# A change to a kernel

A Trainium2 kernel in Tile. Each change is traced through the code before it is run; then its result is given, and at the end why.

## The inputs

From the reference program:

~~~python
D_MODEL = 2048
BATCH = 1
SEQ = 256
DEPTH = 1
PLE_DIM = 256
D_FF = 5632
RET_HEADS = 8
RET_DK = 128
RET_DV = 256
RET_CHUNK = 128
RET_THETA = 10000.0
ATT_HEADS = 16
ATT_KV_HEADS = 4
ATT_DH = 64
WINDOW = 128
ATT_BLOCK = 128
ROPE_THETA = 500000.0
ROPE_DIMS = ATT_DH // 4
LN_EPS = 1e-5
GN_EPS = 1e-5
RET_QK = RET_HEADS * RET_DK
RET_V = RET_HEADS * RET_DV
ATT_Q = ATT_HEADS * ATT_DH
ATT_KV = ATT_KV_HEADS * ATT_DH
IN_SIZES = (RET_QK, RET_QK, RET_V, RET_V, ATT_Q, ATT_KV, ATT_KV, D_MODEL, D_MODEL)
D_IN = sum(IN_SIZES)
SPLIT_POINTS = tuple(int(v) for v in np.cumsum(IN_SIZES)[:-1])
kernel_name = "hybrid_retention_swa_sink_macaron_deepnorm"
_drawn_inputs = setup_inputs
def setup_inputs(seed: int = 0) -> dict:
    key = jax.random.key(seed)
    ks = jax.random.split(key, 20)
    f32 = jnp.float32
    beta = (8.0 * DEPTH) ** -0.25
    def nrm(k, shape, scale):
        return jax.random.normal(k, shape, f32) * scale
    x = jax.random.normal(ks[0], (BATCH, SEQ, D_MODEL), f32)
    p = jax.random.normal(ks[1], (DEPTH, BATCH, SEQ, PLE_DIM), f32)
    offset = jax.random.randint(ks[2], (BATCH, 1), 0, 4096, dtype=jnp.int32)
    positions = offset + jnp.arange(SEQ, dtype=jnp.int32)[None, :]
    ln_g = 1.0 + nrm(ks[3], (DEPTH, 4, D_MODEL), 0.02)
    ln_b = nrm(ks[4], (DEPTH, 4, D_MODEL), 0.02)
    w_ffn1_gu = nrm(ks[5], (DEPTH, D_MODEL, 2 * D_FF), D_MODEL ** -0.5)
    w_ffn1_down = nrm(ks[6], (DEPTH, D_FF, D_MODEL), beta * D_FF ** -0.5)
    w_in = nrm(ks[7], (DEPTH, D_MODEL, D_IN), D_MODEL ** -0.5)
    ret_gn_g = 1.0 + nrm(ks[8], (DEPTH, RET_V), 0.02)
    att_sinks = nrm(ks[9], (DEPTH, ATT_HEADS), 1.0)
    w_ret_out = nrm(ks[10], (DEPTH, RET_V, D_MODEL), RET_V ** -0.5)
    w_att_out = nrm(ks[11], (DEPTH, ATT_Q, D_MODEL), ATT_Q ** -0.5)
    w_mix_out = nrm(ks[12], (DEPTH, D_MODEL, D_MODEL), beta * D_MODEL ** -0.5)
    w_ffn2_gu = nrm(ks[13], (DEPTH, D_MODEL, 2 * D_FF), D_MODEL ** -0.5)
    w_ffn2_down = nrm(ks[14], (DEPTH, D_FF, D_MODEL), beta * D_FF ** -0.5)
    w_ple_gate = nrm(ks[15], (DEPTH, D_MODEL, D_MODEL), D_MODEL ** -0.5)
    w_ple_proj = nrm(ks[16], (DEPTH, PLE_DIM, D_MODEL), beta * PLE_DIM ** -0.5)
    return {"x": x, "p": p, "positions": positions, "ln_g": ln_g, "ln_b": ln_b,
            "w_ffn1_gu": w_ffn1_gu, "w_ffn1_down": w_ffn1_down, "w_in": w_in,
            "ret_gn_g": ret_gn_g, "att_sinks": att_sinks, "w_ret_out": w_ret_out,
            "w_att_out": w_att_out, "w_mix_out": w_mix_out, "w_ffn2_gu": w_ffn2_gu,
            "w_ffn2_down": w_ffn2_down, "w_ple_gate": w_ple_gate, "w_ple_proj": w_ple_proj}
def setup_inputs(seed=0):
    import zlib
    import numpy as np
    out = dict(_drawn_inputs(seed))
    spreads = {}
    factors = {}
    for name, (base, spread) in spreads.items():
        noise = np.random.default_rng([zlib.crc32(name.encode()), seed]).standard_normal(out[name].shape)
        drawn = base * np.exp(spread * noise) if base else spread * noise
        out[name] = __import__('jax').numpy.asarray(drawn.astype(out[name].dtype))
    for name, factor in factors.items():
        out[name] = (out[name] * factor).astype(out[name].dtype)
    return out
~~~

## The kernel

This version passes the check below. Parts that the changes do not touch are left out, as marked.

~~~python
from contextlib import ExitStack
import concourse.bass as bass
import concourse.tile as tile
from concourse import mybir
from concourse._compat import with_exitstack
from concourse.masks import make_identity
F32 = mybir.dt.float32
F32R = mybir.dt.float32r
I32 = mybir.dt.int32
AF = mybir.ActivationFunctionType
ALU = mybir.AluOpType
PSUM = bass.MemoryType.PSUM
P = 128
S = 256
D = 2048
FF = 5632
HR, DK, DV = 8, 128, 256
HA, HKV, DH = 16, 4, 64
WINDOW = 128
ALPHA = 2.0**0.25
LN_EPS = 1e-5
GN_EPS = 1e-5
KD = D // P
KF = FF // P
HELD_MIX = 4
FRONT = 6
WARM = 19
BUSY = 12, 2
FRONT_PAIRS = 3
# ... lines 30 to 35 stand in the diff
BIG = 3.0e38
MAGIC = 12582912.0
INV_2PI = 0.15915494309189535
TWO_PI = (6.283203125, -1.7814338207244873e-05, -3.4824552130885422e-09, 2.489120021209601e-13)
@with_exitstack
def layer(ctx: ExitStack, tc: tile.TileContext, io):
    nc = tc.nc
    sync, act, dve, pool, pe = nc.sync, nc.scalar, nc.vector, nc.gpsimd, nc.tensor
    const = ctx.enter_context(tc.tile_pool(name="const", bufs=1))
    big = ctx.enter_context(tc.tile_pool(name="big", bufs=1))
    slots = ctx.enter_context(tc.tile_pool(name="slots", bufs=SLOTS))
    small = ctx.enter_context(tc.tile_pool(name="small", bufs=3))
    dram = ctx.enter_context(tc.tile_pool(name="dram", bufs=1, space=bass.MemoryType.DRAM))
    psum = ctx.enter_context(tc.tile_pool(name="psum", bufs=8, space=PSUM))
    def bank(name):
        return psum.tile([P, 512], F32, tag="ps", name=name)
    def banks(name):
        return [bank(name + str(j)) for j in range(2)]
    def slot(shape, dt, name):
        return slots.tile(shape, dt, tag="slot", name=name)
    def half(name):
        return slot([P, 2, 256], F32, name)
    plan = []
    def chunk_of(key):
        name, at = key[0], key[1:]
        if name.endswith("_gu"):
            j, gu, c = at
            w = io[name][2 * j : 2 * j + 2, gu, c // 2, :, c % 2 * 2 : c % 2 * 2 + 2, :]
            return w.rearrange("g p k n -> p g (k n)")
        if name[-1] == "2":
            j, c = at
            w = io[name[:-1]][j : j + 2, c // 2, :, c % 2 * 2 : c % 2 * 2 + 2, :]
            return w.rearrange("g p k n -> p g (k n)")
        return io[name][at]
    def split(dst_hi, dst_lo, src, lo_engine=None):
        act.copy(dst_hi, src)
        (lo_engine or dve).tensor_tensor(dst_lo, src, dst_hi, ALU.subtract)
    class Chunk:
        def __init__(self, key, pieces=1, queue=None):
            src = chunk_of(key)
            self.key, self.paired = key, key[0].endswith("_gu") or key[0][-1] == "2"
            self.name = "_".join(map(str, key))
            self.raw = slot(list(src.shape), F32, "r" + self.name)
            n = src.shape[2] // pieces
            self.parts = [slice(j * n, j * n + n) for j in range(pieces)]
            for at in self.parts:
                (queue or sync).dma_start(self.raw[:, :, at], src[:, :, at])
        def make_hi(self):
            self.hi, self.lo = (slot(list(self.raw.shape), F32R, w + self.name) for w in "hl")
        def make_part(self, at):
            split(self.hi[:, :, at], self.lo[:, :, at], self.raw[:, :, at])
        def make(self):
            self.make_hi()
            split(self.hi, self.lo, self.raw)
        def of(self, v, kk):
            if self.paired:
                return v.rearrange("p g (k n) -> p g k n", k=2)[:, :, kk, :]
            return v[:, kk, :]
        def columns(self, kk):
            return self.of(self.hi, kk), self.of(self.lo, kk)
    class Single:
        loads, makes, keeps, time = 1, 2, 2, 12
        def __init__(self, key):
            self.key = key
        def load(self, **how):
            self.chunk = Chunk(self.key, **how)
        def make(self):
            self.chunk.make()
    class Seven:
        loads, makes, keeps, time = 2, 6, 7, 21
        def __init__(self, key, other):
            self.key, self.other = key, other
        def load(self):
            self.a, self.b = Chunk(self.key), Chunk(self.other)
        def make(self):
            a, b = self.a, self.b
            nm = a.name
            b11, b21, b12, b22 = a.of(a.raw, 0), a.of(a.raw, 1), b.of(b.raw, 0), b.of(b.raw, 1)
            u, v = (slot([P, 2, 512], F32, w + nm) for w in "uv")
            def shaped(x):
# ... lines 116 to 134 left out
        loads, makes, keeps, time = 6, 3, 7, 21
# ... lines 136 to 192 left out
    def fill(must=False):
        while True:
# ... lines 195 to 203 left out
            first = loaded[0] if loaded else plan[0] if plan else None
            queued += sum(u.time for u in loaded)
            if plan and queued < room["far"] and plan[0].loads + first.makes <= left:
# ... lines 207 to 228 left out
        room.update(slots=n, ahead=ahead, far=far)
# ... lines 230 to 270 left out
    def features_out(groups, n_k, rhs, before=None):
# ... lines 272 to 276 left out
    class Sum:
        def __init__(self, ap, n):
            self.ap, self.n, self.left = ap, n, n
        def add(self, left, right):
# ... lines 281 to 284 left out
            first = self.left == self.n
            self.left -= 1
            pe.matmul(o, al, bh, start=first, stop=False)
# ... lines 288 to 295 left out
    def tokens_out(key, n_k, lhs, ps, n=512, before=None):
# ... lines 297 to 309 left out
    def block(name, units, keys, lhs, forms, sums, fold, before=None):
        sevens = [p for kind, p in units if kind != "P"]
        if sevens:
            p1, p6, p7, q5 = (Sum(bank(f"{name}s{j}"), len(sevens)) for j in range(4))
        for j, (kind, p) in enumerate(units):
# ... lines 315 to 332 left out
            if p == sevens[-1]:
# ... lines 334 to 338 left out
            if p == sevens[-1]:
# ... lines 340 to 360 left out
    def units_of(order, sevens, ahead=()):
        sevens, ahead = list(sevens), list(ahead)
        plain = [p for p in range(KD // 2) if p not in sevens + ahead]
        of = {"S": sevens, "D": ahead, "P": plain}
        return [(kind, of[kind].pop(0)) for kind in order]
# ... lines 366 to 383 left out
    def paired_out(key, n_k, lhs, ps, before=None):
# ... lines 385 to 473 left out
        at = slice(k0 % 8 * P, (k0 % 8 + nk) * P)
# ... lines 475 to 477 left out
        at = slice(k0 % 8 * P, (k0 % 8 + nk) * P)
# ... lines 479 to 483 left out
        ps = bank(f"lnps{i}{t}{k0}").rearrange("p (a b) -> p a b", a=4)[:, :nk]
# ... lines 485 to 493 left out
    class Norm:
# ... lines 495 to 518 left out
        def more(self, t, c):
            ln_normal(self.y, t, *self.mvr[t], *self.vectors, 4 * c, 4)
        def turn(self, t, c):
            args = self.y, t, self.i, self.new
            if c < 3 and (t, c + 1) != self.put_off:
                self.more(t, c + 1)
# ... lines 525 to 530 left out
        def follow(self, n, events):
            while events and events[0][0] == n:
# ... lines 533 to 537 left out
                elif what == "more":
                    self.more(*self.put_off)
# ... lines 540 to 564 left out
        def first(self, steps, lhs, sums, events):
# ... lines 566 to 595 left out
            raw, pt = p_raws.pop(), slot([P, 2, 512], F32R, "pt")
            split(pt[:, :, :S], pt[:, :, S:], raw)
            p_parts.append(pt)
    def put_by(blks, between):
        pt = p_parts.pop()
        lhs = lambda k: (pt[:, k, :S], pt[:, k, S:])
        done_blks = []
        for j, blk in enumerate(blks):
            u = take(("w_pp", blk, 0))
            ps = banks(f"pp{blk}")
            sums = [Sum(b, 2) for b in ps]
            for t in range(2):
                tokens_chunk(u.chunk, 0, lhs, sums, (t,))
                if t:
                    done(u)
                between(2 * j + t + 1)
            done_blks.append((blk, ps))
        for blk, ps in done_blks:
            v = slot([P, 2, 512], F32, f"pps{blk}")
            for t in range(2):
                act.copy(v[:, t], ps[t])
            pp[blk] = dram.tile([P, 2, 512], F32, name=f"ppd{blk}")
            sync.dma_start(pp[blk], v)
    ident = const.tile([P, P], F32, name="ident")
    make_identity(nc, ident)
    cst = const.tile([P, 6], F32, name="cst")
    newton = cst[:, 4:6]
    mask = const.tile([P, 384], F32, name="mask")
    gn = const.tile([P, KD], F32, name="gn")
    sink = const.tile([P, HA], F32, name="sink")
    trig = {}
    few = const.tile([P, 3], F32, name="few")
    warm = few[:, 0:1]
    roots = {LN_EPS: few[:, 1:2], 4 * LN_EPS: few[:, 2:3]}
    ht = big.tile([P, KD, 512], F32R, tag="ht", name="xt")
    def load_constants():
        act.dma_start(cst, io["cst"])
        act.dma_start(mask, io["mask"])
        act.dma_start(gn, io["gn"])
        act.dma_start(sink, io["att_sinks"].broadcast_to([P, HA]))
    x_columns = [
        io["x"][0, :, c * 512 : (c + 1) * 512].rearrange("(t p) n -> p t n", t=2) for c in range(4)
    ]
    rows = {i: [dram.tile([P, 2, 512], F32, name=f"y{i}{c}") for c in range(4)] for i in range(2)}
    def rotary_table(nm):
        inv, sgn = (0, 2) if nm == "r" else (1, 3)
        pos_i = slot([P, S], I32, "pos_i" + nm)
        act.dma_start(pos_i, io["positions"].broadcast_to([P, S]))
        pos = slot([P, S], F32, "pos" + nm)
        yield
        dve.tensor_copy(pos, pos_i)
        table = slot([P, 2, S], F32, "trig" + nm)
        cos, sin = trig[nm] = table[:, 0, :], table[:, 1, :]
        w = slot([P, 4, S], F32, "rot" + nm)
        ang, n, na, nb = (w[:, j, :] for j in range(4))
        dve.tensor_scalar(ang, pos, cst[:, inv : inv + 1], None, ALU.mult)
        dve.tensor_scalar(n, ang, INV_2PI, MAGIC, ALU.mult, ALU.add)
        dve.tensor_scalar(n, n, MAGIC, None, ALU.subtract)
        dve.tensor_scalar(na, n, 1.0 / 2048.0, MAGIC, ALU.mult, ALU.add)
        dve.tensor_scalar(na, na, MAGIC, 2048.0, ALU.subtract, ALU.mult)
        dve.tensor_tensor(nb, n, na, ALU.subtract)
        yield
        for who, j in ((na, 0), (nb, 0), (na, 1), (nb, 1), (na, 2), (nb, 2), (na, 3)):
            dve.scalar_tensor_tensor(ang, who, -TWO_PI[j], ang, ALU.mult, ALU.add)
            if who is nb:
                yield
        yield
        dve.tensor_scalar(n, ang, 3.1415925, -3.1415925, ALU.min, ALU.max)
        yield
        act.activation(nb, n, AF.Sin)
        yield
        dve.tensor_scalar(sin, nb, cst[:, sgn : sgn + 1], None, ALU.mult)
        dve.tensor_scalar(na, ang, 1.5707963267948966, None, ALU.add)
        dve.tensor_scalar(n, na, 3.141592653589793, -6.283185307179586, ALU.is_gt, ALU.mult)
        dve.tensor_tensor(na, na, n, ALU.add)
        dve.tensor_scalar(na, na, 3.1415925, -3.1415925, ALU.min, ALU.max)
        yield
        act.activation(cos, na, AF.Sin)
        yield
    def gu_units(name, j):
# ... lines 676 to 690 stand in the diff
        )
        while sevens or plain:
            for kind, of in (("S", sevens), ("P", plain)):
                if of:
                    first.append((kind, of.pop(0)))
        plain = [p for p in range(KF // 2) if p // 2 not in SEVEN_DOWN]
        second = [("P", p) for p in plain[:2]]
        rest = plain[2:]
        for g in SEVEN_DOWN:
            for e in range(2):
                second += [("S", 2 * g + e), ("P", rest.pop(0))]
        return first, second + [("P", p) for p in rest[:-n_held]], rest[-n_held:]
    def down_keys(name, b):
        return lambda n, p: (name + "_down", 2 * b + n, p)
# ... lines 705 to 711 stand in the diff
    def ffn(name, i, ht, norm, keep, residual, keepers, away):
        if i == 0:
            slots_for_weights(9)
        rhs = lambda k: (ht[:, k, :S], ht[:, k, S:])
        raws = []
        made = {}
        def forms(p):
            return made[p // 2](p % 2)
        def turned(j, v):
            raw = slot([P, 4, S], F32, f"{name}a{j}")
            raws.append(raw)
            ps = banks(f"{name}t{j}")
            for k in range(4):
                for t in range(2):
                    at = slice(k % 2 * S + t * P, k % 2 * S + t * P + P)
                    pe.transpose(ps[k // 2][:, at], v[:, t, k * P : (k + 1) * P], ident)
            for h in range(2):
                act.copy(raw[:, 2 * h : 2 * h + 2], ps[h].rearrange("p (b n) -> p b n", b=2))
        acts = {}
        def convert(g):
            hi, lo = (slot([P, 4, S], F32R, f"{name}a{w}{g}") for w in "hl")
            split(hi, lo, raws[g])
            acts[g] = hi, lo
        for j in range(KF // 4):
            pg, pu = banks(f"{name}g{j}"), banks(f"{name}u{j}")
            units = gu_units(name, j)
            n_of = {(0, 0): KD, (0, 1): KD, (1, 0): KD, (1, 1): KD}
            for kind, p in units:
                if kind != "P":
                    for at in ((0, 0), (0, 1), (1, 0)):
                        n_of[at] -= 1
                    n_of[1, 1] -= 2
            sums = [[Sum((pg, pu)[n][t], n_of[t, n]) for n in range(2)] for t in range(2)]
            got = []
            if norm is not None and j == 0:
                front, units = units[:FRONT_PAIRS], units[FRONT_PAIRS:]
                steps = [(gu_keys(name, 0)(n, p), 2 * p, n) for _, p in front for n in range(2)]
                norm.first(steps, rhs, sums, (
                    (3, (1, 0)), (5, "more"), (5, (1, 1)), (7, (0, 2)), (8, (1, 2)), (9, (0, 3)), (10, (1, 3)), (10, "go"),
                ))
                slots_for_weights(24)
            def before(u, j=j, offset=KD // 2 - len(units)):
                u += offset
                if j == 0 and norm is None and u % 2 == 0:
                    first_chunk(u // 2)
                    if u == 6:
                        slots_for_weights(24)
                    if u == 2:
                        load_constants()
                if j == 0 and u == 7:
                    for g in sorted({p // 2 for p in SEVEN}):
                        hi, lo = (slot([P, 8, P], F32R, f"{name}f{w}{g}") for w in "hl")
                        made[g] = seven_forms(keep[g], hi, lo)
                    if name == "f2":
                        g = AHEAD[1][0] // 2
                        made[g] = forms_of([ht[:, 4 * g : 4 * g + 4, :]], f"{name}f{g}")
                if name == "f2" and j in AHEAD and u == 0:
                    slots_for_weights(AHEAD_SLOTS - j)
                if j == KF // 4 - 1 and u in (4, 6):
                    convert(u // 2 - 2)
            block(f"{name}{j}", units, gu_keys(name, j), rhs, forms, sums, lambda *a: got.extend(seven_common(*a)), before)
            if got:
                g, v = got
                for x, ps in ((g, pg), (v, pu)):
                    for t in range(2):
                        dve.tensor_tensor(x[:, t], x[:, t], ps[t], ALU.add)
                act.activation(g, g, AF.Silu)
                dve.tensor_tensor(v, g, v, ALU.mult)
            else:
                v = slot([P, 2, 512], F32, f"{name}v{j}")
                for t in range(2):
                    act.activation(v[:, t], pg[t], AF.Silu)
                for t in range(2):
                    dve.tensor_tensor(v[:, t], v[:, t], pu[t], ALU.mult)
            later(2, lambda j=j, v=v: turned(j, v))
        stats = small.tile([P, 2, 4, 6], F32, tag="stats", name=name + "st", bufs=1)
        def others(n, ahead=45):
            slots_for_weights(SLOTS - 4 - n - (2 if lazy else 0), ahead, max(90, ahead + 12))
        lhs = lambda k: tuple(a[:, k % 4, :] for a in acts[k // 4])
# ... lines 791 to 797 stand in the diff
            n_of[b] = {(t, n): KF - (2 * s if t and n else s) for t in range(2) for n in range(2)}
        def fold(b):
            def f(*a):
                e, w = seven_common(*a)
                for x, v in ((y[2 * b], e), (y[2 * b + 1], w)):
                    dve.scalar_tensor_tensor(x, x, 2.0 * ALPHA, v, ALU.mult, ALU.add)
            return f
        def before_unit(u):
            if u == 0 and name == "f1":
                lazy.append(rotary_table("r"))
            g = u // 2 + 2
            others(2 * KF // 4 - max(0, KF // 4 - 1 - g) + (2 if u >= 10 else 0))
            if u % 2 == 0:
                if 2 <= u < 2 + 2 * len(SEVEN_DOWN):
                    at = u // 2 - 1
                    made[SEVEN_DOWN[at]] = seven_forms(raws[SEVEN_DOWN[at]], space[:, 2 * at], space[:, 2 * at + 1])
                if g < KF // 4:
                    convert(g)
            if u in (11, 12):
                y[u - 11] = load_columns(residual, u - 11, name + "y")
        pn = [banks(f"{name}d{n}") for n in range(2)]
        sums = [[Sum(pn[n][t], n_of[0][t, n]) for n in range(2)] for t in range(2)]
        block(f"{name}d0", first, down_keys(name, 0), lhs, forms, sums, fold(0), before_unit)
        for n in range(2):
            for t in range(2):
                dve.tensor_tensor(y[n][:, t], y[n][:, t], pn[n][t], ALU.add)
        for n in range(2):
            block_stats(stats, y, n)
        last_ahead = 136
        last = {}
        for at, (kind, p) in enumerate(second + [("P", p) for p in held]):
            last[p // 2] = at
        def before_unit(u):
            others(2 * sum(at >= u for at in last.values()) + (4 if u < 12 else 9), 45 if u < len(second) - 5 else last_ahead)
            if u in (11, 12):
                y[u - 9] = load_columns(residual, u - 9, name + "y")
            if u == 13:
                load_for_norm(i)
            if u == len(second) - 1:
                make_for_norm()
                quiet(i < 2)
        pt_ = [banks(f"{name}e{t}") for t in range(2)]
        sums = [[Sum(pt_[t][n], n_of[1][t, n]) for n in range(2)] for t in range(2)]
        block(f"{name}d1", second, down_keys(name, 1), lhs, forms, sums, fold(1), before_unit)
        slots_for_weights(27, last_ahead, last_ahead + 24)
        steps = [(down_keys(name, 1)(n, p), 2 * p, n) for n in range(2) for p in held]
        def combine(sl, p):
            dve.tensor_tensor(sl, sl, p, ALU.add)
        norm = Norm((2, 3), sums, combine, y, stats, i, 4 * LN_EPS, keepers, away, (0, 3))
        if i < 2:
            events = ((8, (0, 0)), (10, (0, 1)), (11, (0, 2)), (12, "make"), (12, "make"), (12, "sums"))
            norm.run(steps, lhs, events, (0, 1), 4)
        else:
            norm.run(steps, lhs, ((9, (0, 0)), (11, (0, 1))))
        return norm
    def joined(ps, name, dst=None):
        lo = half(name + "lo")
        v = half(name + "v") if dst is None else dst
        for f in range(2):
            act.copy(lo[:, f], ps[f][:, S:])
            dve.tensor_tensor(v[:, f], ps[f][:, :S], lo[:, f], ALU.add)
        return v
    def rotate(ps, name, dst, cos, sin, shuffle):
        q = joined(ps, name)
        qs = half(name + "sh")
        dve.stream_shuffle(qs, q, shuffle)
        c, s = (v[:, None, :].broadcast_to([P, 2, S]) for v in (cos, sin))
        dve.tensor_tensor(q, q, c, ALU.mult)
        dve.tensor_tensor(qs, qs, s, ALU.mult)
        dve.tensor_tensor(dst, q, qs, ALU.add)
    SH_R = [(i + 16) % 32 for i in range(32)]
    SH_A = [i + 8 if i < 8 else i - 8 if i < 16 else i for i in range(32)]
    GATE_UNITS = units_of("PPSSPSSP", (0, 1, 2, 3))
    RET_UNITS = units_of("PPPSPSPP", (0, 1))
    gate_keys = lambda b: lambda n, p: ("w_in_f2", 29 + 4 * b + 2 * n, p)
    ret_keys = lambda b: lambda n, p: ("w_ret2", 4 * b + 2 * n, p)
    def plan_mixers():
        plan_tokens(("w_rv", 0), KD)
        for grp in range(8):
            plan_features([("w_in_f", grp)], KD)
# ... lines 878 to 899 left out
    def mixers(ht, norm, residual, keepers, away):
# ... lines 901 to 914 left out
        ps = banks("rv0")
        sums = [[Sum(ps[t], KD)] for t in range(2)]
        norm.first([(("w_rv", 0, c), 2 * c, 0) for c in range(FRONT)], rhs, sums, (
            (5, (1, 0)), (6, (1, 1)), (8, (1, 2)), (8, "more"), (9, (1, 3)), (10, (0, 3)), (10, "go"),
# ... lines 919 to 926 left out
        ahead = [(gu_keys("f2", j)(0, p), gu_keys("f2", j)(1, p)) for j in AHEAD for p in AHEAD[j]]
# ... lines 928 to 1046 left out
        ps = banks("av")
# ... lines 1048 to 1140 left out
        at = [[] for _ in range(40)]
# ... lines 1142 to 1223 left out
        ps = banks("mo3")
        sums = [[Sum(ps[t], KD)] for t in range(2)]
        make_for_norm()
        first = KD // 2 - HELD_MIX
        slots_for_weights(26, 136, 160)
        for c in range(first):
# ... lines 1230 to 1233 left out
        steps = [(("w_mix", 3, c), 2 * c, 0) for c in range(first, KD // 2)]
# ... lines 1235 to 1237 left out
    def embedding(ht, norm, y):
        stats = small.tile([P, 2, 4, 6], F32, tag="stats", name="plst", bufs=1)
        def finish(blk, ps, sg, t, pieces=1):
# ... lines 1241 to 1312 left out
        for blk in range(4):
# ... lines 1314 to 1317 left out
            if blk == 0:
# ... lines 1319 to 1321 left out
                norm.first(steps, lhs, [[s] for s in sums], (
                    (1, (0, 2)), (1, "sums"), (5, (1, 0)), (6, (1, 1)), (7, (1, 2)), (7, "more"), (8, (1, 3)),
# ... lines 1324 to 1365 left out
    def load_x_chunk(c):
# ... lines 1367 to 1373 left out
        for at in parts:
# ... lines 1375 to 1381 left out
        first, second = (u.chunk for u in ready)
        split_x(c, parts[0])
        first.make_part(first.parts[0])
        split_x(c, parts[1])
        first.make_part(first.parts[1])
        for at in second.parts:
            second.make_part(at)
# ... lines 1389 to 1393 left out
        ps = bank("warm")
        for _ in range(WARM):
            pe.transpose(ps[:, :P], ident, ident)
    with tc.manual_schedule():
# ... lines 1398 to 1401 left out
        plan_ffn("f1")
# ... lines 1403 to 1405 left out
        plan_ffn("f2")
        for blk in range(4):
            plan_tokens(("w_pg", blk), KD)
        kept = sorted({p // 2 for p in SEVEN})
        warm_up()
        norm = ffn("f1", 0, ht, None, x_parts, x_columns, (), rows[0])
        norm = mixers(norm.new, norm, rows[0], kept, rows[1])
        norm = ffn("f2", 2, norm.new, norm, norm.keep, rows[1], (), None)
        embedding(norm.new, norm, norm.y)
        assert not (plan or loaded or ready or side or lazy) and not room["used"]
def kernel(**inputs):
# ... lines 1417 to 1438 left out
    order = lane // 32 * 16 + lane % 16 + 64 * half_of
    rq, rk = (w.reshape(D, HR, DK)[:, :, order].reshape(D, HR * DK) for w in (rq, rk))
# ... lines 1441 to 1500 left out
~~~

## The check

Each version is built for the chip and then run in the instruction-level simulator with its race detector on. The run must end, and the outputs must be finite and agree with the reference within bounds. A version can fail by a data race, a semaphore race, a deadlock, NaN or inf, wrong values, a read of memory that it has not written, or a refusal by the build. The simulator fills memory that was never written with NaN and refuses most reads of bytes that still belong to an earlier tile. Tile gives a tile its slot at its first write; tiles of one tag take their slots in the order in which the code first writes them, while other ready work may be reordered; a deadlock over slots is found when the kernel is built. The race detector takes semaphore waits and drains, with what follows from them, as order. Queue order serves between TensorE's matmuls and transposes, except in the row-tile case below; on another engine it does not order a compute instruction's write after an earlier compute instruction's read, whatever the distance. It also counts as data races, when nothing orders them, two engines on one PSUM bank and 32-partition quadrant, reads included; two matmuls from different row tiles of one tiling mode into one bank and quadrant; and two Pool instructions in which different Q7 cores both read or both write the same 16 partitions, the cores being counted from each operand's start partition. A wait on an engine's compute instruction covers its earlier compute instructions. Most reads of SBUF or PSUM bytes last written under another tensor's name are refused, padding included.

## Change 1, to the kernel above

~~~diff
--- before.py
+++ after.py
@@ -30,6 +30,7 @@
 HELD_PAIRS = 2, 3
 SLOTS = 46
 SEVEN = (0, 1, 2, 3)
+MORE = {"f1": (3, 7), "f2": (3, 7, 9)}
 AHEAD = {1: (4, 5), 2: (4,), 3: (4, 5), 4: (4,), 5: (4, 5), 7: (4, 5)}
 AHEAD_SLOTS = 32
 SEVEN_DOWN = (6, 7, 8, 9)
@@ -676,15 +677,18 @@
         if j == 0:
             return [("P", p) for p in range(KD // 2)]
         if name == "f2" and j in AHEAD:
-            return units_of(*(("PPSDSDSP", SEVEN[:3]) if j % 2 else ("PPSSDSSP", SEVEN)), AHEAD[j])
-        order = "PPSSPSSP" if j % 2 == 0 else "PPSPSPSP"
+            order = ("PSDSSDSP" if j in MORE[name] else "PPSDSDSP") if j % 2 else "PPSSDSSP"
+            return units_of(order, SEVEN[: order.count("S")], AHEAD[j])
+        order = "PPSSPSSP" if j % 2 == 0 or j in MORE[name] else "PPSPSPSP"
         return units_of(order, SEVEN[: order.count("S")])
     def gu_keys(name, j):
         return lambda n, p: (name + "_gu", j, n, p)
-    def down_units(n_held):
+    def down_units(n_held, more):
         first = [("P", p) for p in range(2 * SEVEN_DOWN[0])]
         g = SEVEN_DOWN[0]
         sevens = [2 * h for h in SEVEN_DOWN[:3]] + [2 * SEVEN_DOWN[2] + 1, 2 * SEVEN_DOWN[3]]
+        if more:
+            sevens.append(2 * SEVEN_DOWN[3] + 1)
         plain = [p for p in range(2 * g, KF // 2) if p not in sevens]
         plain = [p for p in plain if p < 2 * SEVEN_DOWN[2]] + sorted(
             (p for p in plain if p >= 2 * SEVEN_DOWN[2]), key=lambda p: p < 2 * SEVEN_DOWN[3] + 2
@@ -705,7 +709,7 @@
     def plan_ffn(name):
         for j in range(KF // 4):
             block_units(gu_units(name, j), gu_keys(name, j))
-        first, second, held = down_units(HELD_PAIRS[name == "f2"])
+        first, second, held = down_units(HELD_PAIRS[name == "f2"], name == "f1")
         block_units(first, down_keys(name, 0))
         block_units(second, down_keys(name, 1))
         plan.extend(Single(down_keys(name, 1)(n, p)) for n in range(2) for p in held)
@@ -791,7 +795,7 @@
         y = {}
         space = big.tile([P, 2 * len(SEVEN_DOWN), 8, P], F32R, tag="ht", name=name + "forms")
         made = {}
-        first, second, held = down_units(HELD_PAIRS[name == "f2"])
+        first, second, held = down_units(HELD_PAIRS[name == "f2"], name == "f1")
         n_of = {}
         for b, units in enumerate((first, second + [("P", p) for p in held])):
             s = sum(kind == "S" for kind, p in units)
~~~

### Trace

1. Hunks in order.
- `MORE` is a new Python dict listing block numbers for "f1" and "f2". It owns no buffer.
- `gu_units`: f2 blocks 3 and 7 take "PSDSSDSP" instead of "PPSDSDSP". Blocks 3 and 7 of f1 and block 9 of f2 take "PPSSPSSP" instead of "PPSPSPSP". This touches tag "slot", tag "ps", the sums and the plan order.
- `down_units` gains `more`, which appends pair 19 to the sevens of the first half of the down product.
- `plan_ffn` passes `name == "f1"`.
- `ffn` passes the same expression, and `n_of` follows from the units.

2. Are the unit lists still complete? `units_of` splits `KD // 2` = 8 pairs.
- f2, j=3: "PSDSSDSP" holds four S, two D and two P. `SEVEN[:4]` = 0,1,2,3; `AHEAD[3]` = (4, 5); plain = 6, 7. The list is P6 S0 D4 S1 S2 D5 S3 P7, eight units with each pair once.
- j=7 has the same `AHEAD` entry and the same list.
- j=1 and j=5 are not in `MORE`, so they keep three S with `order.count("S")` = 3.
- Even AHEAD blocks 2 and 4: "PPSSDSSP" has four S, one D and three P, as before.
- f1 j=3: P4 P5 S0 S1 P6 S2 S3 P7. f2 j=9 is not in `AHEAD`, so it takes that list too.
No pop runs dry and no pair is left over.

3. Do the operands of the added S pair exist? The gate product reads `made[p // 2](p % 2)`. The new pair is 3, so it reads `made[1](1)`. At j=0, u=7 the loop `for g in sorted({p // 2 for p in SEVEN})` makes groups 0 and 1. The D pairs 4 and 5 use group 2, made there through `AHEAD[1][0] // 2` = 2. All writers precede block 3. Even blocks already read pair 3 through the same entry, so these bytes have a named writer.

4. Do the accumulation counts still close? In the gate blocks every kind other than P lowers three entries by one and `n_of[1, 1]` by two. f2 j=3 has six such units: 16-6 = 10, 10, 10 and 16-12 = 4. The two P units give each sum four k-tiles, which agrees with 4 for (1,1); each of the six sevens adds one to the other three sums, 4+6 = 10. For f1 j=3: 16-4 = 12 and 16-8 = 8; four P units give 8, and 8+4 = 12. Start and stop flags therefore fall on the right matmuls. The side sums take `len(sevens)`, here 6 or 4.

5. Run `down_units` for f1. Sevens are 12, 14, 16, 17, 18, then 19. Plain from 12 to 21 is 13, 15, 20, 21. The alternating loop gives S12 P13 S14 P15 S16 P20 S17 P21 S18 and, with plain empty, S19. With the twelve leading P units that is 22 units. Then s = 6, so `n_of[0]` is 44-6 = 38 and 44-12 = 32. Sixteen P units give 32, plus six sevens 38. This agrees. `second` is untouched, as it builds its own list. f2 keeps its five sevens, and the plan call uses the same argument as the `ffn` call, so `take` meets the planned keys.

6. Are the forms of S19 written before it reads them? `made[SEVEN_DOWN[at]]` is filled at u = 2, 4, 6, 8 into `space[:, 2 * at]` and `space[:, 2 * at + 1]`. Group 9 comes at u = 8 with at=3, indices 6 and 7 of eight. S19 runs at u = 21. Its raw, `raws[9]`, comes from `turned(9)`, which was set during block 10 by `later`. This read has its writer 13 units earlier.

7. Pair 19 is now an S, and `convert(9)` still runs at u = 14. Would its tile harm anything, even if it were not read? Pairs 16 and 17 were both S already, in both halves, in the passing version. A tile without readers is released after its writes, which only loosens the slots.

8. S19 is now the last unit of the first half. Is the fold still done before the addition of `pn`? The `block` body tests `p == sevens[-1]`, and the last seven is now 19, met at the last trip. What follows those tests is left out. If the fold waited for a later unit of the same block it would be lost or late; a fold inside that trip scales y by 2·ALPHA before `dve.tensor_tensor(y[n][:, t], y[n][:, t], pn[n][t], ALU.add)`. y[0] and y[1] are loaded at u = 11 and 12, ahead of either place. The printed lines give the condition on the seven itself, which points at the same trip.

9. PSUM: eight buffers in tag "ps". A gate block holds `pg`, `pu` (four) and s0 to s3 (four), hence all eight once its first S has written. `turned(j-1)` takes two more banks through `later(2, ...)`. In f2 block 3 the first S moves from index 2 to index 1. If the transposes are issued after S0, all eight banks would be live until matmuls that stand later in the TensorE queue, and slots for the two banks could not be given: a deadlock at build. If they are issued before S0, the order is four, two, four, and the last of these wait only for `act.copy(raw...)` to read the transposes, which needs nothing later.

10. Which of the two holds depends on what `later` counts. Its body, and `take`, `done` and the loop of `block`, are left out. A P unit consumes two singles, as the keys `(n, p)` in `plan.extend(Single(...) for n in range(2) ...)` show for held pairs, so a count per single is spent after P6 and before S0. A count at the beginning of each unit is also spent before S0. A count at the end of each unit fires after it. The printed lines do not decide. The f1 blocks, f2 j=9 and the down product keep at least two leading P units and are free of the question.

11. SBUF slots: do more Seven units exceed `SLOTS`? The plan entries carry `loads`, `makes` and `keeps`, and `fill` tests `plan[0].loads + first.makes <= left` against `room`. f2 j=3 has 32-3 = 29 slots for weights and j=7 has 25; a Seven needs 2 loads and 6 makes, keeping 7. Adjacent S units occur already in "PPSSPSSP". No new tile size and no new pool appear, so the footprint is unchanged.

12. Engines: every new unit reuses the instruction forms of existing S units, with the same shapes, F32R operands and PSUM outputs. PSUM reads by VectorE and ScalarE stay ordered by the tile dependencies. Numerically, a few more seven-product blocks add rounding with split hi and lo parts, the same kind that already serves most blocks; a crossing of the bound is unlikely.

13. Weighing. Counts, forms, keys and plan agree everywhere printed. The riskiest new access is the write of s0 to s3 by S0 at index 1 of f2 blocks 3 and 7 beside the banks of `turned`; the line that bears on it is `later(2, lambda j=j, v=v: turned(j, v))`, with the question whether the two steps are spent by the leading P unit. The next risk is the fold at the final unit. The forecast is a pass, with a build deadlock over PSUM buffers as the main alternative.

Verdict before the run: it passes the check (chance of passing: 68 in 100).

### Result

The version deadlocked.

~~~text
DeadlockException: Deadlock detected!
Tile f2t20_14296 (needed by I-14298, InstMatmult from kernel.py::731) is waiting for a slot of tag 'ps' of pool 'psum' (bufs=8); all of that tag's slots are held by f23s0_14197, f23s1_14198, f23s2_14199, f23s3_14200, f2g30_14193, f2g31_14194, f2u30_14195, f2u31_14196.
If the tiles on a line above must be live at the same time, raise bufs= for their tag or give some of them another tag.
  line 1501, in kernel: with tile.TileContext(nc) as tc:
~~~

## Trying a fix

Steps 9 and 10 found this: in f2 block 3, `f23s0` to `f23s3` join the four `f2g3`/`f2u3` banks, and the transpose into `f2t20` follows them. The delay in `later(2, ...)` must end before the `S` at index 1, in block 7 too.

~~~diff
--- before.py
+++ after.py
@@ -788,5 +788,6 @@
                 for t in range(2):
                     dve.tensor_tensor(v[:, t], v[:, t], pu[t], ALU.mult)
-            later(2, lambda j=j, v=v: turned(j, v))
+            soon = name == "f2" and j + 1 in AHEAD and j + 1 in MORE[name]
+            later(1 if soon else 2, lambda j=j, v=v: turned(j, v))
         stats = small.tile([P, 2, 4, 6], F32, tag="stats", name=name + "st", bufs=1)
         def others(n, ahead=45):
~~~

A delay of one likely puts the transposes between P6 and S0, so the bank order is four, two, four and no wait points forward. Blocks 3 and 7 keep four S. `raw` takes its SBUF slot one unit earlier, while weights may still hold the previous room, which could deadlock tag `slot`. The fold after S19, the last unit of the f1 down block, rests on left-out lines and remains a risk. Chance of passing: 74 in 100.

The patched version passed the check.

The pass confirms that `later(1 if soon else 2, ...)` cures the deadlock reported in f2 block 3, and that block 7, which the message does not name, builds too. Both blocks keep four `S`; the version was not run on a chip. That the delay ends between P6 and S0 remains a guess at left-out lines. The try's worries over `raw` and the fold after S19 did not come true. No part of the change is given up.

## Why change 1 failed

The rule comes from the kernel: the eight slots of tag "ps" are one 2 KiB bank each, and the Trainium skill's page on PSUM gives 8 banks per partition, so `bufs` cannot be raised.

Before the change, each gate order of `ffn` opened with two P units. Likely the transposes of `turned` were then issued before the side sums took slots, and gave their two banks back after `act.copy`. After the change the first S of f2 block 3 took `f23s0` to `f23s3` before `f2t20` was written. All eight banks then belonged to sums whose remaining matmuls the code writes after that transpose, an order that `tc.manual_schedule()` keeps on TensorE, so none could be given back to it.

On a chip. The build stops while the instructions are being ordered, so no program exists and nothing reaches a chip.

The trace in hindsight. Step 9 described the fault and the block. Step 10 then left it open: "A count at the end of each unit fires after it. The printed lines do not decide." It offered two counts as safe against one that would not be, and step 13 weighed that as a pass. That one P unit spends both counts, one per single, stayed a question in step 13: the printed line shows two singles per pair only for the held pairs, and none shows that `later` counts by single. The deadlock shows that the transposes came after the first S.

The body of `later` is left out, but the printed orders carry evidence. Its argument is 2, and every earlier gate order of `ffn`, "PPSSPSSP", "PPSPSPSP", "PPSDSDSP" and "PPSSDSSP", opens with two P units, as does the all-P list of block 0. Only "PSDSSDSP" breaks that pattern, in a tag with four plus four banks and none to spare. That should have made the deadlock the forecast.

Step 8's worry over the fold at the final unit is no fault: the patched version keeps that unit. The counts of steps 2, 4 and 5 hold.

To carry over. When a change moves a unit that opens new PSUM banks earlier in a block, recount the tag at the moment deferred work first writes its banks. If the deferral count equals the smallest number of bank-free leading units in the existing orders, suspect that the existing orders rely on it. An order with fewer leading units then needs a check of the deferral, and a shorter deferral for that block may be enough, as it was here.
